# A change to a kernel

A Trainium2 kernel in Tile for eight cores. Each change is traced through the code before it is run; then its result is given, and at the end why.

## The inputs

From the reference program:

~~~python
D_MODEL = 1024
BATCH = 1
SEQ = 1024
DEPTH = 1
D_MIX = D_MODEL
N_MIXERS = 4
GROUP_WIDTH = D_MIX // N_MIXERS
HEAD_DIM = 64
EPS = 1e-6
MASK_VALUE = -1e30
FOX_HEADS = GROUP_WIDTH // HEAD_DIM
FOX_BLOCK = 128
SSD_HEADS = GROUP_WIDTH // HEAD_DIM
SSD_GROUPS = 2
SSD_STATE = 64
SSD_CONV = 4
SSD_CHUNK = 128
SSD_CONV_DIM = GROUP_WIDTH + 2 * SSD_GROUPS * SSD_STATE
GLA_HEADS = 4
GLA_KEY_DIM = GROUP_WIDTH // 2
GLA_HEAD_K = GLA_KEY_DIM // GLA_HEADS
GLA_HEAD_V = GROUP_WIDTH // GLA_HEADS
GLA_GATE_RANK = 16
GLA_TAU = 16.0
GLA_CHUNK = 64
HGRN_HEADS = 4
HGRN_EXPAND = 64
HGRN_FDIM = HGRN_HEADS * HGRN_EXPAND
HGRN_HEAD_V = GROUP_WIDTH // HGRN_HEADS
HGRN_CHUNK = 16
N_MEM = 256
XA_HEADS = 4
XA_HEAD_DIM = D_MODEL // XA_HEADS
D_FF = 256 * ((8 * D_MODEL // 3 + 255) // 256)
FFN_CONV = 3
D_IN = sum(IN_SPLITS)
kernel_name = 'hybrid_fox_ssd_gla_hgrn2_block'
~~~

The reference program's inputs, by name, type and shape, before any split over the cores:

~~~text
x: bfloat16 [1, 1024, 1024]
mem: bfloat16 [1, 256, 1024]
ln_mix: bfloat16 [1, 1024]
w_in: bfloat16 [1, 1024, 3352]
w_out: bfloat16 [1, 1024, 1024]
fox_f_bias: bfloat16 [1, 4]
fox_qn: bfloat16 [1, 64]
fox_kn: bfloat16 [1, 64]
fox_on: bfloat16 [1, 64]
ssd_conv_w: bfloat16 [1, 4, 512]
ssd_conv_b: bfloat16 [1, 512]
ssd_dt_bias: bfloat16 [1, 4]
ssd_a_log: bfloat16 [1, 4]
ssd_d: bfloat16 [1, 4]
ssd_norm: bfloat16 [1, 256]
gla_w_g2: bfloat16 [1, 16, 128]
gla_b_g2: bfloat16 [1, 128]
gla_norm: bfloat16 [1, 64]
hgrn_lb_logits: bfloat16 [1, 256]
hgrn_norm: bfloat16 [1, 64]
ln_xattn: bfloat16 [1, 1024]
mem_norm: bfloat16 [1024]
xa_wq: bfloat16 [1, 1024, 1024]
xa_wkv: bfloat16 [1, 1024, 2048]
xa_wo: bfloat16 [1, 1024, 1024]
xa_qn: bfloat16 [1, 256]
xa_kn: bfloat16 [1, 256]
ln_ffn: bfloat16 [1, 1024]
ffn_w_up: bfloat16 [1, 1024, 5632]
ffn_conv_w: bfloat16 [1, 3, 2816]
ffn_conv_b: bfloat16 [1, 2816]
ffn_w_down: bfloat16 [1, 2816, 1024]
~~~

## The kernel

This version passes the check below. Parts that the changes do not touch are left out, as marked.

~~~python
from contextlib import ExitStack
import numpy as np
from concourse import bass, mybir
F32, F16, BF16, I16 = mybir.dt.float32, mybir.dt.float16, mybir.dt.bfloat16, mybir.dt.int16
ALU = mybir.AluOpType
ACT = mybir.ActivationFunctionType
AX = mybir.AxisListType
T, D, EPS = 1024, 1024, 1e-6
GROUPS = [list(range(8))]
def input_shard_spec():
    return {}
def kernel(tc, ins, outs):
    nc = tc.nc
    V, S, G, P_, SY = nc.vector, nc.scalar, nc.gpsimd, nc.tensor, nc.sync
    out = outs[0]
    pid = nc.partition_id()
    def mm(o, l, r, start, stop, **kw):
        return P_.matmul(o, l, r, start=start, stop=stop, skip_group_check=True, **kw)
    def act(o, i, f, **kw):
        return S.activation(o, i, f, **kw)
    def tt(o, a, b, op, e=None):
        return (e or V).tensor_tensor(o, a, b, op)
    def stt(o, a, s, b, op0, op1, e=None):
        return (e or V).scalar_tensor_tensor(o, a, s, b, op0, op1)
    def ts(o, a, s1, s2, op0, op1=None, e=None):
        if s2 is None:
            return (e or V).tensor_scalar(o, a, s1, None, op0)
        return (e or V).tensor_scalar(o, a, s1, s2, op0, op1)
# ... lines 29 to 56 left out
    ):
# ... lines 58 to 60 left out
        ident, bones, ones, maskT = (c32[:, i * 128 : (i + 1) * 128] for i in range(4))
        identb, negm = c16[:, 0:128], c16[:, 128:256]
        rows = cp.tile([128, 128], BF16, name="rows")
        cols = cp.tile([128, 128], F32, name="cols")
        mixed = cp.tile([128, T], F16, name="mixed")
        xown = cp.tile([128, D], BF16, name="xown")
        kvm = cp.tile([128, 512], F16, name="kvm")
        kv = cp.tile([128, 8, 512], F16, name="kv")
        mr = cp.tile([128, 8, 128], F16, name="mr")
        sel = cp.tile([128, 8], F32, name="sel")
# ... lines 71 to 78 stand in the diff
        V.memset(onesb[:], 1.0)
        wout = wp.tile([128, 8, D], BF16, name="wout", tag="wout")
        wq = wp.tile([128, 8, D], BF16, name="wq", tag="wq")
        wo = wp.tile([128, 8, D], BF16, name="wo", tag="wo")
        wdn = wp.tile([128, 16, D], BF16, name="wdn")
        ek = ExitStack()
        kw_ = ek.enter_context(tc.sbuf_pool(name="kvw", bufs=1))
        mt = kw_.tile([128, D], BF16, name="mt")
        mn = kw_.tile([128, D], F16, name="mn")
        mnT = kw_.tile([128, 8, 128], F16, name="mnT")
        wkv = kw_.tile([128, 8, 512], BF16, name="wkv")
        kst = kw_.tile([128, 2], F32, name="kst")
# ... lines 91 to 94 left out
        RB = xp.tile([128, T], F32, name="RB")
        rc = xp.tile([128, 8], F32, name="rc")
        sm = xp.tile([128, 20], F32, name="sm")
        wg = xp.tile([16, 64], BF16, name="wg")
        wrawf = xp.tile([128, 8 * 528], BF16, name="wraw")
        wraw = wrawf[:].rearrange("p (k c) -> p k c", k=8)
        wf = xp.tile([128, 8 * 528], F16, name="w")
        w = wf[:].rearrange("p (k c) -> p k c", k=8)
        V.memset(rows[:], 0.0)
        CW, CB, LX, LF, MN, QN, KN, LM = 0, 66, 88, 96, 104, 112, 114, 116
        for o_, n_, src in (
            (LM, 8, ins["ln_mix"][0, :]),
            (MN, 8, ins["mem_norm"][:]),
            (QN, 2, ins["xa_qn"][0, :]),
            (KN, 2, ins["xa_kn"][0, :]),
            (LX, 8, ins["ln_xattn"][0, :]),
            (LF, 8, ins["ln_ffn"][0, :]),
# ... lines 112 to 118 stand in the diff
            (128, (512, 640, 1284, 1348, 1544, 1608, 2840, 2968)),
            (128, (768, 770, 1412, 1476, 1672, 1736, 3096, 3224)),
            (16, (0, 0, 1540, 1542, 2056, 2056, 2056, 2056)),
        )
        def loads(m):
            half = pid % 2
            def cl(c, src1d, n, p0=0):
                G.dma_start(out=sm[p0 : p0 + n, c : c + 1], in_=src1d.rearrange("(p o) -> p o", o=1))
# ... lines 127 to 146 left out
        with tc.sbuf_pool(name="fp", bufs=1) as fp, tc.psum_pool(name="fps", bufs=1) as ps:
# ... lines 148 to 155 left out
            src = w_in[0, :, :].rearrange("(k p) c -> p k c", p=128)
            o = 0
            for width, tab in SEGS:
# ... lines 159 to 162 left out
                SY.dma_start(out=wraw[:, :, o : o + width], in_=src[:, :, bass.ds(off, width)])
                o += width
            SY.dma_start(out=mt[:], in_=ins["mem"][0, bass.ds(mh * 128, 128), :])
            src = ins["xa_wkv"][0, :, :].rearrange("(k p) c -> p k c", p=128)
            for i in range(2):
                SY.dma_start(out=wkv[:, :, i * 256 : i * 256 + 256], in_=src[:, :, bass.ds(hd * 256 + i * 1024, 256)])
            identh = cp.tile([128, 128], F16, name="identh")
            V.tensor_copy(identh[:], ident)
# ... lines 171 to 182 stand in the diff
                    pt = ps.tile([128, 512], BF16, name="pt", bufs=4)
                    for b in range(4):
                        P_.transpose(pt[:, b * 128 : (b + 1) * 128], xt[:, hf * 4 + b, k * 128 : (k + 1) * 128], identb)
                    V.tensor_copy(xT[:, k, hf * 512 : hf * 512 + 512], pt[:])
                for b in range(hf * 4, hf * 4 + 4):
                    act(junk[:], xt[:, b, :], ACT.Square, accum_out=ssq[:, b : b + 1])
                s_ = slice(hf * 4, hf * 4 + 4)
                rsq(rc[:, s_], ssq[:, s_], 1.0 / D)
                pr = ps.tile([128, 512], F32, name="pr", bufs=2)
                for b in range(4):
                    d_ = fp.tile([128, 128], F32, name="d_", bufs=2)
# ... lines 194 to 208 stand in the diff
            src = ins[n_][0, :, :].rearrange("(k p) c -> p k c", p=128)
            for h in range(2):
                SY.dma_start(out=t_[:, 4 * h : 4 * h + 4, :], in_=src[:, 4 * h : 4 * h + 4, :])
        wdsrc = ins["ffn_w_down"][0, :, :].rearrange("(k p) c -> p k c", p=128)
        for h in range(2):
            SY.dma_start(out=wdn[:, 8 * h : 8 * h + 8, :], in_=wdsrc[:, 8 * h : 8 * h + 8, :])
        def arm(m):
# ... lines 216 to 218 left out
            ap = st_.enter_context(tc.sbuf_pool(name="a_" + names, bufs=1, reuse_waits="tile"))
            psA_cm = tc.psum_pool(name="aps_" + names, bufs=1)
            psA = psA_cm.__enter__()
            loads(m)
            wlo = ap.tile([128, 8, 256], F16, name="wlo") if m == 0 else None
            def H(t_, hf, n=128):
                return t_[0:n, hf * 512 : hf * 512 + 512]
            def t5(nm, n=128):
                return ap.tile([128, 512], F32, name=nm, tag="t5", bufs=5 if m == 1 else 4)
            def wprep():
                n0 = {0: 386, 1: 320, 2: 320, 3: 512}[m]
# ... lines 230 to 236 stand in the diff
                if m == 1:
                    V.tensor_copy(w[:, :, 384:448], w[:, :, 320:384])
                    tt(w[:, :, 448:450], wraw[:, :, 512:514], l3.to_broadcast([128, 8, 2]), ALU.mult)
                if m == 2:
                    tt(w[:, :, 384:400], wraw[:, :, 512:528], l3.to_broadcast([128, 8, 16]), ALU.mult)
            def projT(c0, n, hf, lo=False):
                pw = psA.tile([128, 512], F32, name="pj", tag="w", bufs=5)
                for k in range(8):
                    mm(pw[0:n, :], w[:, k, c0 : c0 + n], xT[:, k, hf * 512 : hf * 512 + 512], k == 0, k == 7 and not lo)
                if lo:
                    for k in range(8):
                        mm(pw[0:n, :], wlo[:, k, c0 : c0 + n], xT[:, k, hf * 512 : hf * 512 + 512], False, k == 7)
                return pw
            def projtok(dst, c0, n, q_, fdst=None):
                for g2 in range(2):
                    pw = psA.tile([128, 512], F32, name="pv", tag="w", bufs=5)
                    for b2 in range(2):
                        b = q_ * 4 + g2 * 2 + b2
                        for k in range(8):
                            mm(pw[:, b2 * 256 : b2 * 256 + n], xT[:, k, b * 128 : (b + 1) * 128], w[:, k, c0 : c0 + n], k == 0, k == 7)
                    b0 = q_ * 4 + g2 * 2
                    p3 = pw[:].rearrange("p (b c) -> p b c", b=2)
                    rb = rc[:, b0 : b0 + 2].rearrange("p (b o) -> p b o", o=1)
                    tt(dst[:, b0 : b0 + 2, :], p3[:, :, 0:128], rb.to_broadcast([128, 2, 128]), ALU.mult)
                    if fdst is not None:
                        tt(fdst[:, b0 : b0 + 2, :], p3[:, :, 128:130], rb.to_broadcast([128, 2, 2]), ALU.mult)
            def sigm(u, i):
# ... lines 264 to 278 stand in the diff
                    act(kvm[:, j * 128 : j * 128 + 128], pk2[:, j * 128 : j * 128 + 128], ACT.Copy, scale=qkw[:, j : j + 1])
            def silu_proj(dst, c0, hf):
                pw = projT(c0, 128, hf)
                r, u = t5("sr"), t5("su")
                tt(r[:], pw[:], H(RB, hf), ALU.mult)
                sigm(u[:], r[:])
                tt(H(dst, hf), r[:], u[:], ALU.mult, G)
# ... lines 286 to 290 left out
            def out_norm(O, hf, wcol, gate, pn):
                sq, rs = t5("sq"), t5("rs")
                act(sq[:], H(O, hf), ACT.Square)
                mm(pn, bones, sq[:], True, True)
                rsq(rs[:], pn)
                if gate is None:
                    stt(H(mixed, hf), H(O, hf), wcol, rs[:], ALU.mult, ALU.mult)
                else:
                    stt(sq[:], H(O, hf), wcol, rs[:], ALU.mult, ALU.mult)
                    tt(H(mixed, hf), sq[:], H(gate, hf), ALU.mult)
            if m in (2, 3):
# ... lines 302 to 320 left out
                gate = ap.tile([128, T], F16, name="gate", tag="rg")
                g = ap.tile([128, T], F32, name="g")
                for hf in range(2):
                    z, tmp = t5("z"), t5("ltmp")
                    if m == 3:
                        pz = projT(128, 128, hf)
# ... lines 327 to 330 left out
                        pq = projT(0, 128, hf)
                        tt(H(qT, hf), pq[:], H(RB, hf), ALU.mult)
                    else:
                        pz = projT(384, 16, hf)
                        ga = ap.tile([16, 512], F16, name="ga", bufs=2)
                        tt(ga[:], pz[0:16, :], H(RB, hf, 16), ALU.mult)
                        pq = projT(256, 128, hf)
                        pg = psA.tile([128, 512], F32, name="pg", tag="w", bufs=5)
                        mm(pg[0:64, :], wg[:], ga[:], True, True)
                        act(z[0:64], pg[0:64, :], ACT.Identity, bias=bg)
                        log_sig(H(ls, hf, 64), z[0:64], tmp[0:64])
                        stt(H(qT, hf, 64), pq[0:64, :], 32.0**-0.5, H(RB, hf, 64), ALU.mult, ALU.mult)
# ... lines 343 to 352 stand in the diff
                qs = wf[:, 0 : 16 * 128].rearrange("p (c i h b) -> p c i h b", c=8, i=NB, h=2)
                G.memset(qd[0:Pn], 0.0)
                G.memset(qs[0:Pn], 0.0)
                dq = ap.tile([128, T], F32, name="dq", tag="L")
                ef = ap.tile([128, 8, NB], F32, name="ef")
                ee = ap.tile([128, 8], F32, name="ee")
# ... lines 359 to 368 left out
                for cg in range(2):
                    c4 = slice(cg * 4, cg * 4 + 4)
                    tsl = slice(cg * 512, cg * 512 + 512)
# ... lines 372 to 381 left out
                    for h in range(2):
                        hp = slice(h * dk, (h + 1) * dk)
# ... lines 384 to 395 left out
                O = ap.tile([128, T], F32, name="O", tag="K")
                St = Sh = None
                for c in range(8):
                    if c % 2 == 0:
                        po = ps.tile([128, 2, NB, 2, B], F32, name="po", tag="o", bufs=2)
                    pa = ps.tile([128, NB, 2, B], F32, name="pa", tag="a", bufs=3)
# ... lines 402 to 424 left out
                    if c % 2 == 1:
                        for h in range(2):
                            hp = slice(h * 64, h * 64 + 64)
                            d_ = O[hp, (c - 1) * 128 : (c + 1) * 128].rearrange("p (c i w) -> p c i w", i=NB, w=B)
# ... lines 429 to 432 left out
                    if c % 4 == 3:
                        pn = ps.tile([128, 512], F32, name="pn", tag="n", bufs=1)
                        out_norm(O, c // 4, wcol, gate, pn[:])
            if m == 1:
                hv, cwx, cwb, cwc, gn = sm[:, 0:3], sm[:, 3:8], sm[:, 8:13], sm[:, 13:18], sm[:, 18:19]
# ... lines 438 to 443 left out
                Bh = ap.tile([128, T], F16, name="Bh")
                G.memset(Bh[64:128, :], 0.0)
                selh = ap.tile([128, 256], F32, name="selh")
# ... lines 447 to 454 left out
                AB = ap.tile([128, T], F32, name="AB")
                EA = ap.tile([128, T], F32, name="EA")
                for hf in range(2):
                    pw = psA.tile([128, 512], F32, name="pj", tag="w", bufs=5)
                    for k in range(8):
                        mm(pw[:], wdt[:, k, :], xT[:, k, hf * 512 : hf * 512 + 512], k == 0, k == 7)
                    z, tmp = t5("z"), t5("ltmp")
                    tt(z[:], pw[:], H(RB, hf), ALU.mult)
                    ts(z[:], z[:], hv[:, 0:1], None, ALU.add)
                    act(tmp[:], z[:], ACT.Abs)
                    act(tmp[:], tmp[:], ACT.Exp, scale=-1.0)
                    act(tmp[:], tmp[:], ACT.Ln, bias=1.0)
                    stt(H(dt, hf), z[:], 0.0, tmp[:], ALU.max, ALU.add)
# ... lines 468 to 533 stand in the diff
                        mm(pb[:, h * 128 : (h + 1) * 128], selh[:, h * 128 : h * 128 + 128], AB[:, cs], True, True)
                    Bp = ap.tile([128, 128], F16, name="Bp", bufs=2)
                    sg = ap.tile([128, 256], F32, name="sg", bufs=2)
                    M = ap.tile([128, 256], F16, name="M", bufs=2)
# ... lines 538 to 544 stand in the diff
                        ts(Bp[:, h * 64 : (h + 1) * 64], xb[:, 128:192], sg[:, h * 128 + 127 : h * 128 + 128], cc_[:, 2 + h : 3 + h], ALU.mult, ALU.mult)
                    oc = po[:, c % 2]
                    if c:
                        mm(oc, Sh[:], CE[:, c], True, False)
                    mm(oc, xb[:, 0:128], M[:], c == 0, True)
                    if c < 7:
                        pd = ps.tile([128, 128], F32, name="pd", tag="d", bufs=1)
                        mm(pd[:], Bp[:], xb[:, 0:128], True, True)
# ... lines 553 to 555 left out
                        else:
                            stt(Sn[:], St[:], EA[:, c * 128 + 127 : c * 128 + 128], pd[:], ALU.mult, ALU.add)
                        St = Sn
                        Sh = ap.tile([128, 128], F16, name="Sh", bufs=2)
                        act(Sh[:], Sn[:], ACT.Copy)
# ... lines 561 to 580 stand in the diff
                KA = [ap.tile([128, T], F16, name=f"KA{h}") for h in range(2)]
                QB = [ap.tile([67, T], BF16, name=f"QB{h}") for h in range(2)]
                KB = [ap.tile([67, T], BF16, name=f"KB{h}") for h in range(2)]
                for h in range(2):
# ... lines 585 to 598 stand in the diff
                    ts(fl[:, h, :], fz[:, :, h], fb[:, h : h + 1], None, ALU.add)
                act(ft[:], fl[:], ACT.Abs)
                act(ft[:], ft[:], ACT.Exp, scale=-1.0)
                act(ft[:], ft[:], ACT.Ln, bias=1.0)
                stt(fl[:], fl[:], 0.0, ft[:], ALU.min, ALU.subtract)
                pcs = psA.tile([128, 512], F32, name="pcs", tag="w", bufs=5)
# ... lines 605 to 623 left out
                pct = psA.tile([48, 128], BF16, name="pct", tag="w", bufs=5)
                P_.transpose(pct[:], cp3[:].rearrange("p s c -> p (s c)"), identb)
                crow = ap.tile([48, 128], BF16, name="crow")
                V.tensor_copy(crow[:], pct[:])
                for h in range(2):
                    for s3 in range(3):
                        G.dma_start(
# ... lines 631 to 667 stand in the diff
                    pa = ps.tile([128, 1024], F32, name="pa", tag="S", bufs=2)
                    for j0 in range(0, nk, 512):
# ... lines 670 to 685 stand in the diff
                    pr_ = prs.pop((ib, h))
                    pp_ = ps.tile([128, 1024], F16, name="pp_", tag="p", bufs=2)
                    for jb in range(ib + 1):
                        P_.transpose(pp_[:, jb * 128 : jb * 128 + 128], pr_[:, jb * 128 : jb * 128 + 128], identh[:])
                    pT = ap.tile([128, T], F16, name="pT", bufs=2)
                    if h == 0:
                        V.tensor_copy(pT[:, 0:nk], pp_[:, 0:nk])
                    else:
                        act(pT[:, 0:nk], pp_[:, 0:nk], ACT.Copy)
# ... lines 695 to 713 stand in the diff
                    if 0 <= n - 1 < len(its):
                        trp(*its[n - 1])
                    if n >= 2:
                        pv(*its[n - 2])
            st_.close()
# ... lines 719 to 721 left out
        with tc.collective(replica_groups=GROUPS, shared_outs=[mr[:]], sems=1, stream="a2a") as cc:
            cc.remote_dma_broadcast_einops(
                mr[:], mixed[:].rearrange("p (s t) -> p s t", s=8), remote_sem=cc.sems[0], rearrange="R p S t -> S p R t"
# ... lines 725 to 727 left out
        with tc.collective(replica_groups=GROUPS, shared_outs=[kv[:]], sems=1, stream="kv") as cc:
            cc.remote_dma_broadcast_einops(kv[:], kvm[:], remote_sem=cc.sems[0], repeat="R p f -> S p R f")
            cc.wait_inc(cc.sems[0], 16, acquire=[kv[:]])
        with (
            tc.sbuf_pool(name="up", bufs=1, reuse_waits="tile") as up,
            tc.sbuf_pool(name="mid", bufs=1, reuse_waits="tile") as md,
            tc.psum_pool(name="xps", bufs=1) as xps,
        ):
# ... lines 736 to 745 left out
            src = ins["ffn_w_up"][0, :, :].rearrange("(k p) c -> p k c", p=128)
# ... lines 747 to 749 left out
            h3T = md.tile([128, 8, 130], F16, name="h3T")
            st = md.tile([128, 24], F32, name="st")
            with tc.psum_pool(name="mps", bufs=1) as ps:
                def act8(nm):
                    return md.tile([128, 8, 128], F16, name=nm, tag="hT", bufs=3)
                def big(nm):
                    return ps.tile([128, 1024], F32, name=nm, tag="big", bufs=2)
# ... lines 757 to 763 left out
                    pt = ps.tile([128, 512], F16, name="pt", tag="pt", bufs=2)
# ... lines 765 to 816 left out
                for h in range(4):
# ... lines 818 to 820 left out
                    pt = ps.tile([128, 256], F16, name="pt", tag="pt", bufs=2)
# ... lines 822 to 824 left out
                for h in range(4):
                    for j in range(2):
                        c_ = 2 * h + j
# ... lines 828 to 846 left out
            V.tensor_copy(hal[:].rearrange("p (k t) -> p k t", t=2), h3T[:, :, 128:130])
            with tc.collective(replica_groups=GROUPS, shared_outs=[halr[:]], sems=1, stream="halo") as cc:
                cc.remote_dma_broadcast_einops(halr[:], hal[:], remote_sem=cc.sems[0], repeat="R p f -> S p R f")
                cc.wait_inc(cc.sems[0], 16, acquire=[halr[:]])
            a = md.tile([128, 22, 128], F16, name="a")
            with tc.psum_pool(name="ups", bufs=1) as ps:
                val = md.tile([128, 22, 128], F16, name="val")
                def upmm(dst, f, rhs):
# ... lines 855 to 862 stand in the diff
                    d_, s_ = val[:, f0 : f0 + nf, :], pv[:, 0 : nf * 128].rearrange("p (f t) -> p f t", t=128)
                    if f0 % 8:
                        V.tensor_copy(d_, s_)
                    else:
                        act(d_, s_, ACT.Copy)
                hs = md.tile([128, 16], F32, name="hs")
                ts(hs[:], halr[:, 0, :], sel[:, 0:1], None, ALU.mult)
# ... lines 870 to 897 stand in the diff
                ev = wp.tile([128, 8 * D], BF16, name="every", tag="wo")
                for i, (c0, n) in enumerate(((0, 512), (512, 256), (768, 256))):
                    ns = slice(c0, c0 + n)
                    if i:
                        for f in range(22):
                            down(f, ns)
                    if i % 2:
                        act(fin[:, ns], xr[:, ns], ACT.Copy)
# ... lines 906 to 908 left out
                    with tc.collective(replica_groups=GROUPS, shared_outs=[e_], sems=1, stream=f"fin{i}") as cc:
                        cc.remote_dma_broadcast_einops(e_, fin[:, ns], remote_sem=cc.sems[0], repeat="R p f -> S p R f")
                        cc.wait_inc(cc.sems[0], 16, acquire=[e_])
                    (SY if i % 2 == 0 else S).dma_start(out=out[0, :, ns].rearrange("(r p) d -> p r d", p=128), in_=e_)
~~~

## The check

Each version is built for the chip and then run in the instruction-level simulator with its race detector on. The run must end, and the outputs must be finite and agree with the reference within bounds. A version can fail by a data race, a semaphore race, a deadlock, NaN or inf, wrong values, a read of memory that it has not written, or a refusal by the build. The simulator fills memory that was never written with NaN and refuses most reads of bytes that still belong to an earlier tile. Tile gives a tile its slot at its first write; tiles of one tag take their slots in the order in which the code first writes them, while other ready work may be reordered; a deadlock over slots is found when the kernel is built. The race detector takes semaphore waits and drains, with what follows from them, as order. Queue order serves between TensorE's matmuls and transposes, except in the row-tile case below; on another engine it does not order a compute instruction's write after an earlier compute instruction's read, whatever the distance. It also counts as data races, when nothing orders them, two engines on one PSUM bank and 32-partition quadrant, reads included; two matmuls from different row tiles of one tiling mode into one bank and quadrant; and two Pool instructions in which different Q7 cores both read or both write the same 16 partitions, the cores being counted from each operand's start partition. A wait on an engine's compute instruction covers its earlier compute instructions. Most reads of SBUF or PSUM bytes last written under another tensor's name are refused, padding included.

## Change 1, to the kernel above

~~~diff
--- before.py
+++ after.py
@@ -71,8 +71,8 @@
         epst = cp.tile([128, 2], F32, name="epst")
         V.memset(epst[:, 0:1], EPS)
         V.memset(epst[:, 1:2], float(np.log(EPS)))
-        def rsq(o, i, scale=1.0):
-            act(o, i, ACT.Ln, scale=scale, bias=epst[0 : i.shape[0], 0:1])
+        def rsq(o, i, scale=1.0, eps=None):
+            act(o, i, ACT.Ln, scale=scale, bias=(epst[:, 0:1] if eps is None else eps)[0 : i.shape[0], :])
             act(o, o, ACT.Exp, scale=-0.5)
         S.preload_act_table_set("natural_log_exp_and_others")
         onesb = cp.tile([128, 1], BF16, name="onesb")
@@ -112,7 +112,7 @@
             (CB, 22, ins["ffn_conv_b"][0, :]),
             (CW, 66, ins["ffn_conv_w"][0, :, :].rearrange("j f -> (j f)")),
         ):
-            S.dma_start(out=rows[o_ : o_ + n_, :], in_=src.rearrange("(k p) -> k p", p=128))
+            G.dma_start(out=rows[o_ : o_ + n_, :], in_=src.rearrange("(k p) -> k p", p=128))
         SEGS = (
             (128, (256, 384, 772, 900, 1800, 1928, 2328, 2456)),
             (128, (0, 128, 1028, 1156, 2072, 2200, 2584, 2712)),
@@ -171,12 +171,6 @@
             cmask = cp.tile([128, 128], I16, name="cmask")
             ts(cmask[:], maskT, -0.5, None, ALU.is_gt)
             ssq = fp.tile([128, 8], F32, name="ssq")
-            pt = ps.tile([128, 512], BF16, name="pt", bufs=4)
-            P_.transpose(pt[:, 0:128], rows[:], identb)
-            V.tensor_copy(cols[:], pt[:, 0:128])
-            lnc = cols[:, LM : LM + 8]
-            qkw = cp.tile([128, 2], F32, name="qkw")
-            stt(qkw[:], cols[:, QN : QN + 2], 1.0 / 16.0, cols[:, KN : KN + 2], ALU.mult, ALU.mult)
             junk = fp.tile([128, D], BF16, name="junk")
             for hf in range(2):
                 for k in range(8):
@@ -194,15 +188,12 @@
                     ts(d_[:], ident, rc[:, hf * 4 + b : hf * 4 + b + 1], None, ALU.mult)
                     mm(pr[:, b * 128 : (b + 1) * 128], ones, d_[:], True, True)
                 act(RB[:, hf * 512 : hf * 512 + 512], pr[:], ACT.Copy)
-            act(mn[:], mt[:], ACT.Square, accum_out=kst[:, 0:1])
-            rsq(kst[:, 0:1], kst[:, 0:1], 1.0 / D)
-            ts(mn[:], mt[:], kst[:, 0:1], None, ALU.mult)
-            for q_ in range(2):
-                pt = ps.tile([128, 512], F16, name="pt", bufs=4)
-                for k in range(4):
-                    P_.transpose(pt[:, k * 128 : k * 128 + 128], mn[:, (4 * q_ + k) * 128 : (4 * q_ + k + 1) * 128], identh[:])
-                mcol = cols[:, MN + 4 * q_ : MN + 4 * q_ + 4].rearrange("p (k o) -> p k o", o=1).to_broadcast([128, 4, 128])
-                tt(mnT[:, 4 * q_ : 4 * q_ + 4, :], pt[:].rearrange("p (k t) -> p k t", k=4), mcol, ALU.mult)
+            pt = ps.tile([128, 512], BF16, name="pt", bufs=4)
+            P_.transpose(pt[:, 0:128], rows[:], identb)
+            V.tensor_copy(cols[:], pt[:, 0:128])
+            lnc = cols[:, LM : LM + 8]
+            qkw = cp.tile([128, 2], F32, name="qkw")
+            stt(qkw[:], cols[:, QN : QN + 2], 1.0 / 16.0, cols[:, KN : KN + 2], ALU.mult, ALU.mult)
         SY.dma_start(out=xown[:], in_=x[0, bass.ds(pid * 128, 128), :])
         SY.dma_start(out=sel[:], in_=sel_d[bass.ds(pid, 1), :].rearrange("o f -> (o f)").partition_broadcast(128))
         for t_, n_ in ((wout, "w_out"), (wq, "xa_wq"), (wo, "xa_wo")):
@@ -230,7 +221,7 @@
                 for k in range(8):
                     ts(w[:, k, 0:n0], wraw[:, k, 0:n0], lnc[:, k : k + 1], None, ALU.mult)
                     if m == 0:
-                        stt(wlo[:, k, :], wraw[:, k, 0:256], lnc[:, k : k + 1], w[:, k, 0:256], ALU.mult, ALU.subtract)
+                        stt(wlo[:, k, :], wraw[:, k, 0:256], lnc[:, k : k + 1], w[:, k, 0:256], ALU.mult, ALU.subtract, e=G)
                     if m in (1, 2):
                         ts(w[:, k, 320:384], wraw[:, k, 384:448], lnc[:, k : k + 1], None, ALU.mult, e=G)
                 l3 = lnc.rearrange("p (k o) -> p k o", o=1)
@@ -264,15 +255,26 @@
                 act(u, i, ACT.Exp, scale=-1.0)
                 act(u, u, ACT.Ln, bias=1.0)
                 act(u, u, ACT.Exp, scale=-1.0)
-            def memkv():
-                pk = psA.tile([128, 512], F32, name="pk", tag="w", bufs=5)
+            def memkv(ps=None, eps=None):
+                tg, nb_ = ("w", 5) if ps is None else ("d", 1)
+                ps = ps or psA
+                act(mn[:], mt[:], ACT.Square, accum_out=kst[:, 0:1])
+                rsq(kst[:, 0:1], kst[:, 0:1], 1.0 / D, eps)
+                ts(mn[:], mt[:], kst[:, 0:1], None, ALU.mult)
+                for q_ in range(2):
+                    pt = ps.tile([128, 512], F16, name="mpt", tag=tg, bufs=nb_)
+                    for k in range(4):
+                        P_.transpose(pt[:, k * 128 : k * 128 + 128], mn[:, (4 * q_ + k) * 128 : (4 * q_ + k + 1) * 128], identh[:])
+                    mcol = cols[:, MN + 4 * q_ : MN + 4 * q_ + 4].rearrange("p (k o) -> p k o", o=1).to_broadcast([128, 4, 128])
+                    tt(mnT[:, 4 * q_ : 4 * q_ + 4, :], pt[:].rearrange("p (k t) -> p k t", k=4), mcol, ALU.mult)
+                pk = ps.tile([128, 512], F32, name="pk", tag=tg, bufs=nb_)
                 for k in range(8):
                     mm(pk[:], mnT[:, k, :], wkv[:, k, :], k == 0, k == 7)
                 act(ktok[:], pk[:, 0:256], ACT.Square, accum_out=kst[:, 1:2])
-                rsq(kst[:, 1:2], kst[:, 1:2], 1.0 / 256)
+                rsq(kst[:, 1:2], kst[:, 1:2], 1.0 / 256, eps)
                 act(ktok[:], pk[:, 0:256], ACT.Copy, scale=kst[:, 1:2])
                 V.tensor_copy(kvm[:, 256:512], pk[:, 256:512])
-                pk2 = psA.tile([128, 256], F16, name="pk2", tag="w", bufs=5)
+                pk2 = ps.tile([128, 256], F16, name="pk2", tag=tg, bufs=nb_)
                 for j in range(2):
                     P_.transpose(pk2[:, j * 128 : j * 128 + 128], ktok[:, j * 128 : j * 128 + 128], identh[:])
                 for j in range(2):
@@ -343,10 +345,9 @@
                         tt(H(kT, hf, 64), pq[64:128, :], RB[64:128, hf * 512 : hf * 512 + 512], ALU.mult)
                     V.tensor_tensor_scan(H(g, hf, Pn), H(rm, hf, Pn), H(ls, hf, Pn), 0.0, ALU.mult, ALU.add)
                     projtok(v, 256 if m == 3 else 0, 128, hf)
-                    if hf == 0:
-                        memkv()
                 for hf in range(2):
                     silu_proj(gate, 384 if m == 3 else 128, hf)
+                memkv()
                 psA_cm.__exit__(None, None, None)
                 ps = st_.enter_context(tc.psum_pool(name="aqs_" + names, bufs=1, reuse_waits="tile"))
                 qd = wrawf[:, 0:4096].bitcast(F32).rearrange("p (c i h b) -> p c i h b", c=8, i=NB, h=2)
@@ -468,66 +469,74 @@
                     ts(z[:], H(dt, hf), na[:], None, ALU.mult)
                     V.tensor_tensor_scan(H(AB, hf), H(rm, hf), z[:], 0.0, ALU.mult, ALU.add)
                     act(H(EA, hf), H(AB, hf), ACT.Exp)
-                memkv()
                 raws = {}
-                def conv(c0, n, cwt, acc, hf):
+                selc = ap.tile([128, 2], F32, name="selc")
+                V.tensor_copy(selc[:], selh[:].rearrange("p (h t) -> p h t", h=2)[:, :, 0])
+                def conv(c0, n, cwt, dst, hf):
                     if hf == 0:
-                        raws[c0] = ap.tile([128, T + 4], F32, name="craw", bufs=2)
-                        G.memset(raws[c0][0:n, 0:4], 0.0)
-                    raw = raws[c0]
+                        raw = ap.tile([128, T + 4], F16, name="craw", bufs=2)
+                        G.memset(raw[0:n, 0:4], 0.0)
+                        dg = ap.tile([128, 4, 128], F16, name="dg", bufs=2)
+                        for j in range(4):
+                            ts(dg[0:n, j, 0:n], identh[0:n, 0:n], cwt[0:n, j : j + 1], None, ALU.mult)
+                        raws[c0] = raw, dg
+                    raw, dg = raws[c0]
                     pw = projT(c0, n, hf)
                     o_ = hf * 512
                     tt(raw[0:n, 4 + o_ : 516 + o_], pw[0:n, :], H(RB, hf, n), ALU.mult)
-                    a_ = acc[0:n, o_ : o_ + 512] if acc is not None else t5("ca")[0:n, :]
-                    act(a_, raw[0:n, 4 + o_ : 516 + o_], ACT.Identity, scale=cwt[0:n, 3:4], bias=cwt[0:n, 4:5])
-                    for j in range(3):
-                        stt(a_, raw[0:n, 1 + j + o_ : 513 + j + o_], cwt[0:n, j : j + 1], a_, ALU.mult, ALU.add)
-                    u = t5("cu")
-                    sigm(u[0:n, :], a_)
-                    return a_, u[0:n, :]
-                xsT = ap.tile([128, T], F32, name="xsT")
-                BT = ap.tile([64, T], F32, name="BT")
+                    pc = psA.tile([128, 512], F32, name="pcv", tag="w", bufs=5)
+                    for j in range(4):
+                        mm(pc[0:n, :], dg[0:n, j, 0:n], raw[0:n, 1 + j + o_ : 513 + j + o_], j == 0, j == 3)
+                    act(dst[0:n, o_ : o_ + 512], pc[0:n, :], ACT.Silu, bias=cwt[0:n, 4:5])
+                xsh = ap.tile([128, T], F16, name="xsh")
+                Y = ap.tile([128, T], F32, name="Y")
                 Ch = ap.tile([128, T], F16, name="Ch")
                 CE = wrawf[:, 0:2048].bitcast(F16).rearrange("p (c h t) -> p c h t", c=8, h=2)
                 G.memset(CE, 0.0)
                 gate = ap.tile([128, T], F16, name="gate", tag="rg")
                 for hf in range(2):
-                    a_, u = conv(320, 128, cwc, None, hf)
-                    tt(a_, a_, u, ALU.mult)
-                    act(H(Ch, hf), a_, ACT.Copy)
+                    conv(320, 128, cwc, Ch, hf)
+                for hf in range(2):
+                    conv(256, 64, cwb, Bh, hf)
+                for hf in range(2):
+                    conv(128, 128, cwx, xsh, hf)
+                for hf in range(2):
+                    pw = projT(0, 128, hf)
+                    zz = t5("zz")
+                    tt(zz[:], pw[:], H(RB, hf), ALU.mult)
+                    act(H(gate, hf), zz[:], ACT.Silu)
+                for hf in range(2):
                     for h in range(2):
                         hp = slice(h * 64, h * 64 + 64)
                         tt(
                             CE[hp, hf * 4 : hf * 4 + 4, h, :],
-                            a_[hp, :].rearrange("p (c t) -> p c t", t=128),
+                            Ch[hp, hf * 512 : hf * 512 + 512].rearrange("p (c t) -> p c t", t=128),
                             EA[hp, hf * 512 : hf * 512 + 512].rearrange("p (c t) -> p c t", t=128),
                             ALU.mult,
                         )
-                for hf in range(2):
-                    a_, u = conv(256, 64, cwb, BT, hf)
-                    tt(a_, a_, u, ALU.mult)
-                    act(H(Bh, hf, 64), a_, ACT.Copy)
-                for hf in range(2):
-                    a_, u = conv(128, 128, cwx, xsT, hf)
-                    tt(a_, a_, u, ALU.mult)
-                for hf in range(2):
-                    silu_proj(gate, 0, hf)
+                zb = ap.tile([128, 2], F32, name="zb")
+                ts(zb[:, 0:1], gate[:, T - 1 : T], 0.0, None, ALU.mult)
+                ts(zb[:, 1:2], gate[:, T - 1 : T], 0.0, EPS, ALU.mult, ALU.add)
                 psA_cm.__exit__(None, None, None)
                 ps = st_.enter_context(tc.psum_pool(name="aqs_" + names, bufs=1, reuse_waits="tile"))
                 St = Sh = None
+                pcc = ps.tile([128, 512], F32, name="pcc", tag="n", bufs=1)
+                cca = ap.tile([128, 8, 4], F32, name="cca")
+                for c in range(8):
+                    cs = slice(c * 128, c * 128 + 128)
+                    mm(pcc[:, c * 4 : c * 4 + 2], AB[:, cs], selc[:], True, True)
+                    mm(pcc[:, c * 4 + 2 : c * 4 + 4], dt[:, cs], selc[:], True, True)
+                V.tensor_copy(cca[:], pcc[:, 0:32].rearrange("p (c q) -> p c q", q=4))
                 for c in range(8):
                     cs = slice(c * 128, c * 128 + 128)
                     if c % 2 == 0:
                         po = ps.tile([128, 2, 2, 128], F32, name="po", tag="o", bufs=2)
-                    pc = ps.tile([128, 512], F32, name="pc", tag="c", bufs=2)
-                    P_.transpose(pc[:, 0:128], AB[:, cs], ident)
-                    P_.transpose(pc[:, 128:256], dt[:, cs], ident)
-                    P_.transpose(pc[:, 256:384], xsT[:, cs], ident)
-                    P_.transpose(pc[:, 384:448], BT[0:64, cs], ident[0:64, 0:64])
-                    cc_ = ap.tile([128, 4], F32, name="cc_", bufs=2)
-                    V.tensor_copy(cc_[:].rearrange("p (a b) -> p a b", a=2), pc[:, 0:256].rearrange("p (a b q) -> p a b q", a=2, b=2)[:, :, :, 0])
+                    pc = ps.tile([128, 192], F16, name="pc", tag="c", bufs=2)
+                    P_.transpose(pc[:, 0:128], xsh[:, cs], identh[:])
+                    P_.transpose(pc[:, 128:192], Bh[0:64, cs], identh[0:64, 0:64])
+                    cc_ = cca[:, c, :]
                     xb = ap.tile([128, 192], F16, name="xb", bufs=2)
-                    act(xb[:], pc[:, 256:448], ACT.Copy)
+                    V.tensor_copy(xb[:], pc[:])
                     pb = ps.tile([128, 512], F32, name="pb", tag="b", bufs=2)
                     mm(pb[:, 256:384], Bh[:, cs], Ch[:, cs], True, True)
                     for h in range(2):
@@ -538,7 +547,7 @@
                     for h in range(2):
                         hs = slice(h * 128, h * 128 + 128)
                         stt(sg[:, hs], pb[:, hs], cc_[:, h : h + 1], maskT, ALU.subtract, ALU.min)
-                    act(sg[:], sg[:], ACT.Exp)
+                    act(sg[:], sg[:], ACT.Exp, bias=zb[:, 0:1])
                     for h in range(2):
                         hs = slice(h * 128, h * 128 + 128)
                         stt(M[:, hs], pb[:, 256:384], cc_[:, 2 + h : 3 + h], sg[:, hs], ALU.mult, ALU.mult)
@@ -561,20 +570,21 @@
                     if c % 2 == 1:
                         for h in range(2):
                             hp = slice(h * 64, h * 64 + 64)
-                            x2 = xsT[hp, (c - 1) * 128 : (c + 1) * 128]
+                            tsl = slice((c - 1) * 128, (c + 1) * 128)
                             stt(
-                                x2.rearrange("p (c t) -> p c t", t=128), x2.rearrange("p (c t) -> p c t", t=128),
+                                Y[hp, tsl].rearrange("p (c t) -> p c t", t=128), xsh[hp, tsl].rearrange("p (c t) -> p c t", t=128),
                                 hv[hp, 2:3], po[hp, :, h, :], ALU.mult, ALU.add,
                             )
                     if c % 4 == 3:
                         hf = c // 4
                         y, sq = t5("y"), t5("sq")
-                        tt(y[:], H(xsT, hf), H(gate, hf), ALU.mult)
+                        tt(y[:], H(Y, hf), H(gate, hf), ALU.mult)
                         act(sq[:], y[:], ACT.Square, scale=128.0**-0.5)
                         pn = ps.tile([128, 512], F32, name="pn", tag="n", bufs=1)
                         mm(pn[:], ones, sq[:], True, True)
                         rsq(sq[:], pn[:])
                         stt(H(mixed, hf), y[:], gn, sq[:], ALU.mult, ALU.mult)
+                memkv(ps, zb[:, 1:2])
             if m == 0:
                 fb, nw = sm[:, 0:2], sm[:, 2:5]
                 QA = [ap.tile([128, T], F16, name=f"QA{h}") for h in range(2)]
@@ -585,14 +595,40 @@
                     G.memset(QB[h][64:67, :], -1.0)
                 wprep()
                 ts(nw[:, 1:2], nw[:, 1:2], 0.125, None, ALU.mult)
+                er = ap.tile([128, T], F32, name="er")
+                act(er[:], RB[:], ACT.Ln)
+                act(er[:], er[:], ACT.Exp, scale=-2.0, bias=epst[:, 1:2])
+                def kq(hf):
+                    tsl = slice(hf * 512, hf * 512 + 512)
+                    for i in range(2):
+                        pq = projT(i * 128, 128, hf, lo=True)
+                        sq, rs, qn = t5("sq"), t5("rs"), t5("qn")
+                        act(sq[:], pq[:], ACT.Square)
+                        pn = psA.tile([128, 512], F32, name="pn", tag="w", bufs=5)
+                        mm(pn[:], bones, sq[:], True, True)
+                        tt(rs[:], pn[:], H(er, hf), ALU.add)
+                        act(rs[:], rs[:], ACT.Ln)
+                        act(rs[:], rs[:], ACT.Exp, scale=-0.5)
+                        stt(qn[:], pq[:], nw[:, i : i + 1], rs[:], ALU.mult, ALU.mult)
+                        hi = ap.tile([128, 512], F16, name="hi", bufs=2)
+                        lo = ap.tile([128, 512], F16 if i else BF16, name=f"lo{i}", bufs=1)
+                        act(hi[:], qn[:], ACT.Copy)
+                        tt(lo[:], qn[:], hi[:], ALU.subtract)
+                        for h in range(2):
+                            hp = slice(h * 64, h * 64 + 64)
+                            if i == 0:
+                                V.tensor_copy(KA[h][0:64, tsl], hi[hp, :])
+                                V.tensor_copy(KA[h][64:128, tsl], hi[hp, :])
+                                G.tensor_copy(KB[h][0:64, tsl], lo[hp, :])
+                            else:
+                                V.tensor_copy(QA[h][0:64, tsl], hi[hp, :])
+                                V.tensor_copy(QA[h][64:128, tsl], lo[hp, :])
+                                G.tensor_copy(QB[h][0:64, tsl], hi[hp, :])
+                kq(0)
                 v = ap.tile([128, 8, 128], F16, name="v")
                 fz = ap.tile([128, 8, 2], F32, name="fz")
                 for hf in range(2):
                     projtok(v, 256, 130, hf, fz)
-                memkv()
-                er = ap.tile([128, T], F32, name="er")
-                act(er[:], RB[:], ACT.Ln)
-                act(er[:], er[:], ACT.Exp, scale=-2.0, bias=epst[:, 1:2])
                 fl = ap.tile([128, 2, 8], F32, name="fl")
                 ft = ap.tile([128, 2, 8], F32, name="ft")
                 for h in range(2):
@@ -631,37 +667,15 @@
                             out=KB[h][64 + s3 : 65 + s3, :].rearrange("o (b t) -> o b t", t=128),
                             in_=crow[s3 * 16 + h * 8 : s3 * 16 + h * 8 + 8, :],
                         )
-                for hf in range(2):
-                    tsl = slice(hf * 512, hf * 512 + 512)
-                    for i in range(2):
-                        pq = projT(i * 128, 128, hf, lo=True)
-                        sq, rs, qn = t5("sq"), t5("rs"), t5("qn")
-                        act(sq[:], pq[:], ACT.Square)
-                        pn = psA.tile([128, 512], F32, name="pn", tag="w", bufs=5)
-                        mm(pn[:], bones, sq[:], True, True)
-                        tt(rs[:], pn[:], H(er, hf), ALU.add)
-                        act(rs[:], rs[:], ACT.Ln)
-                        act(rs[:], rs[:], ACT.Exp, scale=-0.5)
-                        stt(qn[:], pq[:], nw[:, i : i + 1], rs[:], ALU.mult, ALU.mult)
-                        hi = ap.tile([128, 512], F16, name="hi", bufs=2)
-                        lo = ap.tile([128, 512], F16 if i else BF16, name=f"lo{i}", bufs=1)
-                        act(hi[:], qn[:], ACT.Copy)
-                        tt(lo[:], qn[:], hi[:], ALU.subtract)
-                        for h in range(2):
-                            hp = slice(h * 64, h * 64 + 64)
-                            if i == 0:
-                                V.tensor_copy(KA[h][0:64, tsl], hi[hp, :])
-                                V.tensor_copy(KA[h][64:128, tsl], hi[hp, :])
-                                G.tensor_copy(KB[h][0:64, tsl], lo[hp, :])
-                            else:
-                                V.tensor_copy(QA[h][0:64, tsl], hi[hp, :])
-                                V.tensor_copy(QA[h][64:128, tsl], lo[hp, :])
-                                G.tensor_copy(QB[h][0:64, tsl], hi[hp, :])
+                kq(1)
+                memkv()
                 psA_cm.__exit__(None, None, None)
                 ps = st_.enter_context(tc.psum_pool(name="aqs_" + names, bufs=1, reuse_waits="tile"))
-                O = wrawf[:, 0 : 2 * T].bitcast(F32)
                 its = [(ib, h) for ib in range(8) for h in range(2)]
                 prs, pTs, pos = {}, {}, {}
+                sm_ = ap.tile([128, 16], F32, name="sm_")
+                ssx = ap.tile([128, 16], F32, name="ssx")
+                rr = ap.tile([128, 16], F32, name="rr")
                 def qk(ib, h):
                     nk = (ib + 1) * 128
                     qs_ = slice(ib * 128, ib * 128 + 128)
@@ -670,16 +684,13 @@
                         n = min(512, nk - j0)
                         mm(pa[:, j0 : j0 + n], QA[h][:, qs_], KA[h][:, j0 : j0 + n], True, False)
                         last = j0 + n == nk
-                        mm(pa[:, j0 : j0 + n], QB[h][:, qs_], KB[h][:, j0 : j0 + n], False, not last)
+                        mm(pa[:, j0 : j0 + n], QB[h][0:67, qs_], KB[h][0:67, j0 : j0 + n], False, not last)
                         if last:
                             mm(pa[:, nk - 128 : nk], identb, negm, False, True)
                     nm = ap.tile([128, 1], F32, name="nm", bufs=4)
                     V.tensor_reduce(nm[:], pa[:, 0:nk], AX.X, ALU.max, negate=True)
                     pr_ = ap.tile([128, T], F16, name="pr_", bufs=3)
-                    sm = ap.tile([128, 1], F32, name="sm", bufs=4)
-                    act(pr_[:, 0:nk], pa[:, 0:nk], ACT.Exp, bias=nm[:], accum_out=sm[:])
-                    V.reciprocal(sm[:], sm[:])
-                    ts(pr_[:, 0:nk], pr_[:, 0:nk], sm[:], None, ALU.mult)
+                    act(pr_[:, 0:nk], pa[:, 0:nk], ACT.Exp, bias=nm[:], accum_out=sm_[:, 2 * ib + h : 2 * ib + h + 1])
                     prs[ib, h] = pr_
                 def trp(ib, h):
                     nk = (ib + 1) * 128
@@ -695,19 +706,27 @@
                     pTs[ib, h] = pT
                 def pv(ib, h):
                     pT = pTs.pop((ib, h))
-                    if ib % 2 == 0 and h == 0:
-                        pos[0] = ps.tile([128, 2, 2, 128], F32, name="po", tag="o", bufs=2)
+                    if ib % 4 == 0 and h == 0:
+                        pos[0] = ps.tile([128, 4, 128], F32, name="po", tag="o", bufs=1)
                     po = pos[0]
+                    hs_ = slice(h * 64, h * 64 + 64)
                     for jb in range(ib + 1):
-                        mm(po[:, ib % 2, h, :], v[:, jb, :], pT[:, jb * 128 : jb * 128 + 128], jb == 0, jb == ib)
-                    if ib % 2 == 1 and h == 1:
+                        mm(po[:, ib % 4, hs_], pT[:, jb * 128 : jb * 128 + 128], v[:, jb, hs_], jb == 0, jb == ib)
+                    c_ = 2 * ib + h
+                    jk = ap.tile([128, 64], F16, name="jk", bufs=2)
+                    act(jk[:], po[:, ib % 4, hs_], ACT.Square, scale=0.125, accum_out=ssx[:, c_ : c_ + 1])
+                    if h == 1:
+                        c2 = slice(2 * ib, 2 * ib + 2)
+                        stt(rr[:, c2], sm_[:, c2], EPS, sm_[:, c2], ALU.mult, ALU.mult)
+                        tt(rr[:, c2], rr[:, c2], ssx[:, c2], ALU.add)
+                        act(rr[:, c2], rr[:, c2], ACT.Ln)
+                        act(rr[:, c2], rr[:, c2], ACT.Exp, scale=-0.5)
+                        on = ap.tile([128, 128], F16, name="on", bufs=2)
                         for hh in range(2):
-                            hp = slice(hh * 64, hh * 64 + 64)
-                            d_ = O[hp, (ib - 1) * 128 : (ib + 1) * 128].rearrange("p (c t) -> p c t", t=128)
-                            (V.tensor_copy if hh else S.copy)(d_, po[hp, :, hh, :])
-                    if ib % 4 == 3 and h == 1:
-                        pn = ps.tile([128, 1024], F32, name="pn", tag="S", bufs=2)
-                        out_norm(O, ib // 4, nw[:, 2:3], None, pn[:, 0:512])
+                            ts(on[:, hh * 64 : hh * 64 + 64], po[:, ib % 4, hh * 64 : hh * 64 + 64], rr[:, 2 * ib + hh : 2 * ib + hh + 1], None, ALU.mult)
+                        pz = ps.tile([128, 128], F16, name="pz", tag="z", bufs=1)
+                        P_.transpose(pz[:], on[:], identh[:])
+                        act(mixed[:, ib * 128 : ib * 128 + 128], pz[:], ACT.Copy, scale=nw[:, 2:3])
                 for n in range(len(its) + 2):
                     if n < len(its):
                         qk(*its[n])
@@ -855,8 +874,15 @@
                     w_ = wup[f // 2]
                     for k in range(8):
                         mm(dst, w_[:, k, (f % 2) * 128 : (f % 2) * 128 + 128], rhs[:, k, :], k == 0, k == 7)
+                dg1 = wp.tile([128, 64, 128], F16, name="dg1", tag="wo")
+                dg2 = md.tile([128, 2, 128], F16, name="dg2")
+                def dgs(i):
+                    return dg1[:, i, :] if i < 64 else dg2[:, i - 64, :]
                 for f0 in range(0, 22, 4):
                     nf = min(4, 22 - f0)
+                    for i in range(3 * f0, 3 * (f0 + nf)):
+                        c_ = CW + (i % 3) * 22 + i // 3
+                        ts(dgs(i), identh[:], cols[:, c_ : c_ + 1], None, ALU.mult)
                     pv = ps.tile([128, 512], F32, name="pv", tag="v", bufs=2)
                     for f in range(nf):
                         upmm(pv[:, f * 128 : f * 128 + 128], 22 + f0 + f, h3T[:, :, 2:130])
@@ -870,28 +896,34 @@
                 for r in range(1, 7):
                     stt(hs[:], halr[:, r, :], sel[:, r : r + 1], hs[:], ALU.mult, ALU.add)
                 V.tensor_copy(h3T[:, :, 0:2], hs[:].rearrange("p (k t) -> p k t", t=2))
-                def cwc(b, j):
-                    return cols[:, CW + j * 22 + b : CW + j * 22 + b + 1]
-                def gates(f0, nf):
-                    pg = ps.tile([128, 512], F32, name="pg", tag="g", bufs=4)
-                    gt = md.tile([128, 3, 128], F32, name="gt", bufs=2)
+                grp = [(f0, min(3, 22 - f0)) for f0 in range(0, 22, 3)]
+                us = {}
+                def up_gate(f0, nf):
+                    pg = ps.tile([128, 390], F32, name="pg", tag="g", bufs=2)
+                    for f in range(nf):
+                        upmm(pg[:, f * 130 : f * 130 + 130], f0 + f, h3T)
+                    us[f0] = u = md.tile([128, 390], F16, name="u", bufs=2)
+                    (S.copy if f0 % 2 else V.tensor_copy)(u[:, 0 : nf * 130], pg[:, 0 : nf * 130])
+                def conv_gate(f0, nf):
+                    u = us.pop(f0)
+                    pc = ps.tile([128, 384], F32, name="pc", tag="c", bufs=2)
+                    sg = md.tile([128, 3, 128], F16, name="sg", bufs=2)
                     for f in range(nf):
                         b = f0 + f
-                        upmm(pg[:, f * 130 : f * 130 + 130], b, h3T)
-                        act(gt[:, f, :], pg[:, f * 130 + 2 : f * 130 + 130], ACT.Identity, scale=cwc(b, 2), bias=cols[:, CB + b : CB + b + 1])
-                        stt(gt[:, f, :], pg[:, f * 130 + 1 : f * 130 + 129], cwc(b, 1), gt[:, f, :], ALU.mult, ALU.add)
-                        stt(gt[:, f, :], pg[:, f * 130 : f * 130 + 128], cwc(b, 0), gt[:, f, :], ALU.mult, ALU.add)
-                    sg = md.tile([128, 3, 128], F16, name="sg", bufs=2)
-                    act(sg[:, 0:nf, :], gt[:, 0:nf, :], ACT.Silu)
+                        fs = slice(f * 128, f * 128 + 128)
+                        for j in range(3):
+                            mm(pc[:, fs], dgs(3 * b + j), u[:, f * 130 + j : f * 130 + j + 128], j == 0, j == 2)
+                        act(sg[:, f, :], pc[:, fs], ACT.Silu, bias=cols[:, CB + b : CB + b + 1])
                     tt(a[:, f0 : f0 + nf, :], sg[:, 0:nf, :], val[:, f0 : f0 + nf, :], ALU.mult)
                 def down(f, ns):
                     mm(xr[:, ns], a[:, f, :], (wdn[:, f, ns] if f < 16 else wdn2[:, f - 16, ns]), False, f == 21)
-                grp = [(f0, min(3, 22 - f0)) for f0 in range(0, 22, 3)]
-                for n in range(len(grp) + 2):
+                for n in range(len(grp) + 3):
                     if n < len(grp):
-                        gates(*grp[n])
-                    if n >= 2:
-                        f0, nf = grp[n - 2]
+                        up_gate(*grp[n])
+                    if 1 <= n <= len(grp):
+                        conv_gate(*grp[n - 1])
+                    if n >= 3:
+                        f0, nf = grp[n - 3]
                         for f in range(f0, f0 + nf):
                             down(f, slice(0, 512))
                 fin = md.tile([128, D], BF16, name="fin", tag="xh", bufs=2)
~~~

### Trace

1. The diff, in order:
 - `rsq` gains an `eps` operand.
 - The `rows` loads move from `S` to `G`.
 - The `cols`, `lnc` and `qkw` block moves below the `RB` loop. The `mn`/`mnT` block leaves `fp`.
 - `wprep` sends the `wlo` stt to `G`.
 - `memkv(ps, eps)` takes over the norm, with PSUM tag `w`/5 or `d`/1. Its calls move.
 - Mixer 1: `conv` by diagonal matmuls (`dg`, F16 `craw`, `pcv`), Silu, `xsh`, `Y`, `selc`, `pcc`/`cca`, `zb`.
 - Mixer 0: `kq(0)`/`kq(1)`, unnormalised softmax, `po` as [128,4,128], `pz`, `sm_`, `ssx`, `rr`.
 - FFN: `dg1` in tag `wo`, `dg2`, `up_gate`, `conv_gate`, lag 3.

2. `rsq`: `(epst[:, 0:1] if eps is None else eps)[0 : i.shape[0], :]` gives the old [n,1] bias. In mixer 1 `zb[:, 1:2]` is gate*0+EPS, so it equals EPS while `gate` is finite. `gate` is written in full by both halves of the Silu loop before `zb` reads column T-1.

3. `rows`: `V.memset(rows[:], 0.0)` precedes the DMAs, and a Pool queue may issue plain DMAs. The transpose into `pt` reads `rows` later. Is `cols` read before its new place? placeholder `qkw` and `lnc` still exist when `arm` runs. PSUM there stays at `pt` 4 and `pr` 2.

4. `wlo` on Pool: `stt(wlo[:, k, :], wraw..., lnc..., w[:, k, 0:256], ..., e=G)`. All operands are in SBUF, so the no-PSUM rule holds. `w[:, k]` comes from VectorE, and Tile supplies that wait. The projection matmuls read `wlo` by the same tracking.
 Does it meet another Pool instruction across Q7 cores? Just before it stands `G.memset(QB[h][64:67, :], -1.0)`. Counted from its start, core 0 writes partition 64 there, while in the stt core 4 serves partitions 64-79. The two write different tensors. If the rule meant partitions with no shared bytes, this pair would have no printed wait between them.
 The passing mixer 1 already prints `G.memset(Bh[64:128, :], 0.0)`, then a full-height `G.memset(CE, 0.0)` and `G.memset(raws[c0][0:n, 0:4], 0.0)`. No printed edge runs from the Bh memset to these, though lines 447-454 are left out. The Trainium skill's GPSIMD page describes the hazard as one core reading bytes that another core wrote, and these share none. A small doubt remains.

5. `memkv` inputs: `mt` and `wkv` are loaded by SY, `identh` is in `cp`, and `mn`, `mnT`, `kst` live in `kvw`, as `wkv` does, so they are live in the arms. In order: Square with accum, `rsq`, scale, then four transposes per `mpt`. An `mpt` is [128,512] F16, 1 KiB, one bank, and the second is written after the first's tt releases it, or in another slot. `pk` is 2 KiB. In tag `d` with one slot, `pk2` is first written after `ktok` exists. The last `pk` readers are two ACT instructions and one V copy, none of which needs `pk2`. No cycle.

6. Mixer 1 banks after `psA`: o 2, c 2, b 2, d 1, n 1 = 8. `pcc` uses `n` and is released by the `cca` copy before the first `pn` at c=3.

7. `conv`: hf=0 zeroes columns 0-3, writes 4-515 and reads 1+j..512+j for j=0..3, so 1..515. hf=1 writes 516-1027 and reads 513..1027. All are written. Tap 3 reads 4+o_, the column that the old scale=`cwt[3:4]` took, and the others match. Three `craw` share two slots; the third (c0=128) waits on c0=320, whose last reader precedes it. For n=64, `dg[0:64, j, 0:64]` is written and read alike. `Bh` rows 64-127 stay zero from the memset.

8. `cca`: `selc` is column 0 of each `selh` block. `pb` uses those blocks to spread AB's row for head h over all outputs, so `AB[:, cs]` as stationary against `selc` gives AB[t] for heads 0 and 1, and likewise `dt`. Columns c*4..c*4+3 are the old AB/AB/dt/dt order. Each matmul starts afresh and none accumulates later, so the cleared bits do no harm.

9. `pc` [128,192] F16: transposes at 0 and 128, even lengths, whole words. `xb` takes 0:128 as x and 128:192 as B, as `Bp` expects. `Y` = xsh*D + po has one PSUM input. `y` reads `Y` for half c//4 after c=3 and c=7, when all four chunks are written.

10. Mixer 0 `kq`: `er` and `nw[:, 1:2]` are prepared before `kq(0)`. t5 has 4 slots; sq, rs, qn are three, taken in order, each freed by earlier readers. KB rows 64-66 still arrive by DMA before `qk`. `QB[h][0:67]` is the full tile height.

11. Softmax: banks are S 2×2, p 2, o 1, z 1 = 8. `mm(po[:, ib % 4, hs_], pT..., v[:, jb, hs_])` gives [query, 64]. For ib=0 there is one trip with start and stop; for ib=7 eight trips. Each start clears the bank's bits, yet every earlier group in that bank has finished, and the data stays. At ib=4 `po` waits for the Square and `on` readers of ib 0-3, all earlier in program order.
 Is the missing division made up? ssx = sum(o²)/64, rr = (EPS*s² + ssx)^-0.5, so o*rr equals the normed o/s. Both columns of `sm_` for ib are written before h=1 reads them. Could F16 `jk` overflow? That needs |o| above 2047 while s is at most 1024; sums of signed v stay far lower. `pz` puts head h at partitions 64h, where `nw[:, 2:3]` and `mixed` expect it.

12. Engines on one `po` bank: ACT squares and V scales while PE may start the next group. The pair is in one tensor, and Tile orders same-bank accesses of two engines.

13. FFN diagonals: 64*128*2 = 16 KiB is the size of `wo`. i runs 0..65, c_ = CW + (i%3)*22 + i//3, and `dgs(3*b+j)` reads CW + j*22 + b. Items 64 and 65 fall in `dg2`. `ev` takes the `wo` slot next; its first use, the fin0 collective, follows the loop whose last `conv_gate` (n=8) read `dg1`. Whether some left-out tile also holds tag `wo` is not shown.

14. FFN loop: banks v 2, g 2, c 2 against the old v 2, g 4. n=0 up(0); n=1 up(1), conv(0); n=8 conv(7); n=10 down for f=21, so `a[21]` is ready. `u` has two slots: u2 waits for conv(0), already issued. Tap j reads `u[f*130+j : +128]`, matching the old offsets 0, 1, 2. The bias moves into Silu. F16 `u` and taps cost little.

15. Weighing: the riskiest new access is the Pool stt on `wlo` beside `memset(QB[h][64:67])`; it closes as sharing no byte with that memset. Second is `dg1` between `wo` and `ev`, which program order closes. No definite fault is found, so the forecast is a pass, with a data race as the leading alternative.

Verdict before the run: it passes the check (chance of passing: 70 in 100).

### Result

The version was refused by the build.

~~~text
ValueError: I-361: Engine Pool is invalid for TensorScalarPtr instruction. Must be DVE. A scalar_tensor_tensor runs only on the Vector engine (DVE), and the compiler refuses the program. Use nc.vector.scalar_tensor_tensor
~~~

## Trying a fix

The message says that a TensorScalarPtr instruction was given to engine Pool, and that a `scalar_tensor_tensor` runs only on the Vector engine. The helper `stt` picks `(e or V).scalar_tensor_tensor`. The changed `wprep` line for `wlo[:, k, :]` passes `e=G`, so with `m == 0` each of the eight trips over `k` asks Pool for this operation. Step 4 examined memory placement and Q7 cores but not whether Pool has the operation. No other printed `stt` call passes an engine; the other printed uses of `G` for arithmetic go through `tt`, `ts` or `tensor_copy`, and those forms stand in the passing kernel. If the call stays a `scalar_tensor_tensor`, the repair must issue it on VectorE. Dropping `e=G` does so in place, whereas splitting it into two Pool operations would need an extra float32 tile.

~~~diff
--- before.py
+++ after.py
@@ -222,5 +222,5 @@
                     ts(w[:, k, 0:n0], wraw[:, k, 0:n0], lnc[:, k : k + 1], None, ALU.mult)
                     if m == 0:
-                        stt(wlo[:, k, :], wraw[:, k, 0:256], lnc[:, k : k + 1], w[:, k, 0:256], ALU.mult, ALU.subtract, e=G)
+                        stt(wlo[:, k, :], wraw[:, k, 0:256], lnc[:, k : k + 1], w[:, k, 0:256], ALU.mult, ALU.subtract)
                     if m in (1, 2):
                         ts(w[:, k, 320:384], wraw[:, k, 384:448], lnc[:, k : k + 1], None, ALU.mult, e=G)
~~~

Without `e=G` the call is again the one of the passing kernel, with the same operands and the same VectorE queue, so this refusal should go. It adds no tile and no PSUM bank. The risk is a second fault that the refusal hid: SBUF space for `dg`, `xsh`, `Y`, `dg1` and `dg2`, whose pools are partly left out, or a race around the moved `memkv` and the new `po` layout. The counts made in the trace favour a pass. Chance of passing: 66 in 100.

The patched version passed the check.

The pass confirms that the refusal came from `e=G` and that the rest of change 1, as it stands, passes together; the patched version was not run on a chip. The patch cures the fault and adds no order. It gives up one part of the change, the `wlo` residual on Pool. Keeping the subtraction there through `tt` would need the scaled weight in an F32 tile first.

## Why change 1 failed

The deciding rule is that a `scalar_tensor_tensor` runs only on the Vector engine, and it comes from the build's message. Before the change the same `stt` had no `e` argument, so the helper fell back to `V`, which kept the line legal.

On a chip. The build refuses this version, so no program exists and nothing reaches a chip.

The trace in hindsight. Step 4 went wrong. It closed legality with "All operands are in SBUF, so the no-PSUM rule holds". That tests the memory only; whether Pool accepts `scalar_tensor_tensor` was never asked. Most of the rest of the step went to Q7 cores beside `QB[h][64:67]`, and step 15 ranked that line riskiest for the wrong reason.

The printed code gave a warning. Its other helper calls that name Pool are `ts` with `None` as second scalar, and `tt`; every other printed `stt` leaves `e` unset. So `e=G` on `stt` was an opcode and engine pair without precedent in the printed lines. That made it the pair to test, though the rule itself came only with the message.

The second doubt in step 4, two Pool instructions on different cores, did name shared partitions: counted from partition 64, the memset's core 0 writes 64 to 66, and core 4 of the full-height write covers them too, in another tensor. Step 4 left a small doubt, and step 15 closed it because the two share no byte, while the check's wording counts partitions. The build refused the failing version before the race detector ran, and in the patched version the `wlo` write is back on VectorE.

To carry over. When a change moves an instruction to another engine through a helper's engine argument, check that the opcode itself is allowed there as well as its operands' memory: `scalar_tensor_tensor` builds only on the Vector engine, while the patched version has `tensor_tensor` on Pool, in `silu_proj`.
